# A change to a kernel

A Trainium2 kernel in raw Bass. Each change is traced through the code before it is run; then its result is given, and at the end why.

## The inputs

From the reference program:

~~~python
D_MODEL = 1024
BATCH = 1
SEQ = 512
DEPTH = 1
CHUNK = 64
Q_BLOCK = 128
POOL_WIDTH = D_MODEL // 2
POOL_WINDOWS = (2, 4, 8, 16)
N_POOL_GROUPS = len(POOL_WINDOWS)
POOL_GROUP = POOL_WIDTH // N_POOL_GROUPS
SB_HEAD_DIM = 64
SB_HEADS = (D_MODEL // 2) // SB_HEAD_DIM
SB_WIDTH = SB_HEADS * SB_HEAD_DIM
IN_WIDTH = POOL_WIDTH + 3 * SB_WIDTH
N_BRANCHES = 2
D_FF = 4 * D_MODEL
RMS_EPS = 1e-6
DEPTH_2 = 2
N_META = 16
N_A_LAYERS = DEPTH_2 // 2
N_B_LAYERS = DEPTH_2 - N_A_LAYERS
NORM_EPS = 1e-6
GDN_QK_HEADS = 8
GDN_V_HEADS = 16
GDN_DK = 128
GDN_DV = 128
GDN_CONV = 4
GDN_CHUNK = 64
GDN_QK_W = GDN_QK_HEADS * GDN_DK
GDN_V_W = GDN_V_HEADS * GDN_DV
GDN_CONV_W = 2 * GDN_QK_W + GDN_V_W
GDN_IN_W = GDN_CONV_W + GDN_V_W + 2 * GDN_V_HEADS
MLA_HEADS = 16
MLA_NOPE = 128
MLA_ROPE = 64
MLA_V = 128
MLA_Q_RANK = 256
MLA_KV_RANK = 128
MLA_QK = MLA_NOPE + MLA_ROPE
MLA_V_W = MLA_HEADS * MLA_V
MLA_IN_W = MLA_Q_RANK + MLA_V_W
ROPE_THETA = 10000.0
def setup_inputs(seed=0):
    out = dict(first_inputs(seed))
    for name, value in second_inputs(seed + 1).items():
        if name != "x":
            out[name + "_2"] = value
    return out
def setup_inputs(seed=0):
    import zlib
    import numpy as np
    out = dict(_drawn_inputs(seed))
    spreads = {}
    factors = {'pool_scale': 3.732,
     'b_gate': 8.0,
     'g_post_mix': 3.021,
     'g_pre_mlp': 3.278,
     'g_post_mlp': 3.426,
     'pre_norm_2': 2.696,
     'post_norm_2': 3.822,
     'gdn_out_norm_2': 5.064,
     'kv_norm_2': 5.725,
     'kv_latent_norm_2': 5.904,
     'mla_q_latent_norm_2': 8.0}
    for name, (base, spread) in spreads.items():
        noise = np.random.default_rng([zlib.crc32(name.encode()), seed]).standard_normal(out[name].shape)
        drawn = base * np.exp(spread * noise) if base else spread * noise
        out[name] = __import__('jax').numpy.asarray(drawn.astype(out[name].dtype))
    for name, factor in factors.items():
        out[name] = (out[name] * factor).astype(out[name].dtype)
    return out
~~~

## The kernel

This version passes the check below. Parts that the changes do not touch are left out, as marked.

~~~python
import concourse.bass as bass
import numpy as np
from concourse import mybir
from contextlib import ExitStack
F32 = mybir.dt.float32
FR = mybir.dt.float32r
BF16 = mybir.dt.bfloat16
ALU = mybir.AluOpType
ACT = mybir.ActivationFunctionType
AX = mybir.AxisListType
P = 128
D = 1024
KT = D // P
SEQ, META = 512, 16
T = META + SEQ
# ... lines 16 to 18 left out
AHEAD = 2
NG = 4
HG = 4
CHUNKS = 5
# ... lines 23 to 31 left out
P_KV = P_GDN + 64
P_MLA = P_KV + 5
# ... lines 34 to 55 left out
def build(nc, A, out):
    ctx = ExitStack()
    with ctx:
# ... lines 59 to 76 left out
        HS = sb("h_split", 2 * KT * T, FR)[:].rearrange("p (h k t) -> p h k t", h=2, k=KT)
# ... lines 78 to 82 left out
        F = sb("work", 9408)
        with nc.sbuf_tensor("y_split", [P, 2 * KT * T], FR) as yt:
            Y = yt[:].rearrange("p (h k t) -> p h k t", h=2, k=KT)
        OV = sb("ov", 2 * KT * T)
# ... lines 87 to 92 left out
        PS = ctx.enter_context(nc.psum_tensor("ps", [P, 8, 512], F32))
# ... lines 94 to 126 left out
        cv = (OV[:, 1064:1064 + T], OV[:, 1592:1592 + T])
        ee = (OV[:, 2120:2120 + T], OV[:, 2648:2648 + T])
        l2s = (OV[:, 3176:3176 + T], OV[:, 3704:3704 + T])
        l2r = (OV[:, 4232:4232 + T], OV[:, 4760:4760 + T])
        def quad(t, at):
            return t[:, at:at + 512].rearrange("p (h n) -> p h n", h=HG)
        M = [quad(OV, 512 * c) for c in range(CHUNKS)]
        TN = [quad(OV, 2560 + 512 * c) for c in range(CHUNKS)]
        AT = [quad(OV, 5120 + 512 * c) for c in range(CHUNKS)]
        U = [quad(AX2, 512 * c) for c in range(CHUNKS)]
        S = quad(OV, 7680)
# ... lines 138 to 142 left out
        VB, KD, R, VN, QD, SQO, RO = (quad(OV, 512 * i) for i in range(7))
        SD = quad(OV, 4112)
        zrow = (OV[:, 3584:3584 + T], qs_f[:, 0:T], F[:, 8448:8448 + T], AX2[:, 2560:2560 + T])
        zsig = small[:, 0:T]
        KN = F[:, 4224:4224 + 4 * T].rearrange("p (h t) -> p h t", h=HG)
        QN = F[:, 6336:6336 + 4 * SEQ].rearrange("p (h t) -> p h t", h=HG)
        QR = F[:, 8384:8384 + 2 * SEQ].rearrange("p (h t) -> p h t", h=2)
        VT = OV[:, 4224:4224 + 5 * 512].rearrange("p (c n) -> p c n", c=CHUNKS)
        PR = (OV[:, 0:T], OV[:, T:2 * T])
        PT = tuple(OV[:, 1100 + 640 * i:1740 + 640 * i].rearrange("p (c n) -> p c n", c=CHUNKS)
                   for i in range(2))
        rt = (OV[:, 2400:2400 + T], OV[:, 2930:2930 + T])
        rk = (OV[:, 3600:3600 + T], OV[:, 5000:5000 + T])
        ckv = AUX[:, 0:2 * T].rearrange("p (h t) -> p h t", h=2)
        cq = AUX[:, 2 * T:2 * T + 4 * SEQ].rearrange("p (h k t) -> p h k t", h=2, k=2)
# ... lines 158 to 164 stand in the diff
                sems[name] = ctx.enter_context(nc.semaphore(name))
            return sems[name]
        landed = [sem(f"landed{i}") for i in range(RING)]
        hi_ready = sem("hi_ready")
        lo_ready = sem("lo_ready")
        used = sem("panel_used")
# ... lines 171 to 174 left out
        def turn(p, i, length):
            return p if i is None else p + i * length
        def split_high(act, p, i=None, length=0):
            s = p % RING
            rounds = 16 * (p // RING + 1)
            act.wait_ge(landed[s], rounds if i is None else rounds + i * (16 * length // RING))
            if p >= RING:
                act.wait_ge(used, turn(p - RING + 1, i, length))
            act.activation(wsp[:, s, 0, :], raw[:, s, :], ACT.Copy).then_inc(hi_ready, 1)
        def split_low(pool, p, i=None, length=0):
            s = p % RING
            pool.wait_ge(hi_ready, turn(p + 1, i, length))
            pool.tensor_tensor(wsp[:, s, 1, :], raw[:, s, :], wsp[:, s, 0, :].bitcast(F32),
                               ALU.subtract).then_inc(lo_ready, 1)
# ... lines 189 to 201 left out
        def tile_512(pe, p, b, x, i=None, length=0, x_ready=None, signal=True):
            pe.wait_ge(lo_ready, turn(p + 1, i, length))
            for kt in range(KT):
                if x_ready is not None:
                    pe.wait_ge(*split_ready(x_ready, kt + 1))
                last = mm3(pe, PS[:, b, :], *panel(p, kt), x[:, 0, kt, META:T], x[:, 1, kt, META:T],
                           kt == 0, kt == KT - 1)
            last.then_inc(used, 1)
        def tile_T(pe, p, b, x, i=None, length=0, x_ready=None):
            pe.wait_ge(lo_ready, turn(p + 1, i, length))
# ... lines 212 to 215 left out
            last.then_inc(used, 1)
# ... lines 217 to 262 left out
        def norm_rsqrt(act, tag, N, wide, b=4):
# ... lines 264 to 271 left out
            act.activation(N["rs"], N["rs"], ACT.Exp, scale=-0.5).then_inc(sem("norm_rs"), 1)
# ... lines 273 to 286 left out
        def norm_high(act, tag, N, at):
            for kt in range(KT):
                act.wait_ge(sem("norm_scaled"), nth(tag, kt + 1, among=SPLITS))
                act.activation(at(0, kt), N["tmp"][kt % 2], ACT.Copy).then_inc(sem("norm_hi"), 1)
# ... lines 291 to 308 left out
        REAL, ALL = slice(META, T), slice(0, T)
        def hs(c):
            return lambda part, kt: HS[:, part, kt, c]
        def nth_conv(g, t):
            return gst(g, 12, 16 + t + 1)
        def nth_z(g, t):
            return gst(g, 12, 16 + 8 + t + 1)
        def nth_mz(g, t):
            return gst(g, 4, 16 + 48 + t + 1)
        def clamp(dve, count, buf):
            dve.wait_ge(sem("sig_exp"), count)
            dve.tensor_scalar(buf, buf, BIG, None, ALU.min).then_inc(sem("sig_min"), 1)
        def sigmoid(act, count, buf, out_ap):
            act.wait_ge(sem("sig_min"), count)
            act.activation(buf, buf, ACT.Ln, bias=1.0).then_inc(sem("sig_ln"), 1)
            act.wait_ge(sem("sig_ln"), count)
            act.activation(out_ap, buf, ACT.Exp, scale=-1.0).then_inc(sem("sigmoid"), 1)
# ... lines 326 to 332 left out
        def gst(i, n, k):
            return i * n + k
# ... lines 335 to 362 left out
        def _(pool):
# ... lines 364 to 369 left out
            pool.memset(F[:, 0:KT * SEQ], 0.0).then_inc(sem("acc_zero"), 1)
# ... lines 371 to 375 left out
            with pool.Fori(0, NG) as g:
                for j in range(8):
                    split_low(pool, P_GDN + AHEAD + j, g, 16)
                for c in range(CHUNKS):
# ... lines 380 to 388 left out
                    pool.tensor_tensor(C0[c % 2][0:n, :, 0:n], m,
                                       mats[0:n, LEVEL, 0:n].unsqueeze(1).to_broadcast([n, HG, n]),
                                       ALU.mult).then_inc(sem("g_c0"), 1)
                for s, (l, c) in enumerate(STEPS):
# ... lines 393 to 397 left out
                    pool.tensor_tensor(CL[s % 2][0:n, :, 0:n], M[c][0:n, :, 0:n],
                                       mats[0:n, LEVEL + l, 0:n].unsqueeze(1).to_broadcast([n, HG, n]),
                                       ALU.mult).then_inc(sem("g_cl"), 1)
# ... lines 401 to 411 left out
        def _(act):
            act.preload_act_table_set("natural_log_exp_and_others")
            act.wait_ge(sem("consts_in"), 32)
            act.activation(ones_r[:, 0, :], mats[:, NEG_TRI, :], ACT.Copy).then_inc(sem("const_act"), 1)
            act.activation(ones_r[:, 1, :], mats[:, NEG_ONES, :], ACT.Copy).then_inc(sem("const_act"), 1)
            act.activation(mats_b[:, 0, :], mats[:, IDENT, :], ACT.Copy).then_inc(sem("const_act"), 1)
            act.activation(mats_b[:, 1, :], mats[:, MASK_SB, :], ACT.Copy).then_inc(sem("const_act"), 1)
            act.activation(mats_b[:, 2, :], mats[:, MASK_MLA, :], ACT.Copy).then_inc(sem("const_act"), 1)
# ... lines 420 to 424 left out
            act.activation(wp_s[:, 0, :], wp_raw, ACT.Copy).then_inc(sem("wp_hi"), 1)
            act.activation(wba_s[:, 0, :, :], wba_raw.rearrange("p (k n) -> p k n", k=KT), ACT.Copy)\
               .then_inc(sem("wp_hi"), 1)
            act.activation(wba_all[:, 512:608], mats[:, ONES, 0:96], ACT.Copy).then_inc(sem("wp_hi"), 1)
            norm_rsqrt(act, "n1", N1, False)
            norm_high(act, "n1", N1, hs(REAL))
            for g in range(4):
                split_high(act, P_U + g + AHEAD)
                act.wait_ge(used, P_U + g + 1)
                if g:
                    act.wait_ge(sem("pool_lo"), g)
                act.activation(pa[:, PADC:], PS[:, g % 2, :], ACT.Copy).then_inc(sem("proj_ev"), 1)
# ... lines 437 to 439 left out
                act.activation(pool_c[0], pool_r, ACT.Copy).then_inc(sem("pool_hi"), 1)
                act.wait_ge(sem("pool_scaled"), g + 1)
                act.activation(Y[:, 0, g, REAL], pool_r, ACT.Copy).then_inc(sem("pool_y"), 1)
            with act.Fori(0, 4) as i:
                for j, dst in enumerate((qf, kf, vf)):
                    split_high(act, P_PAIR + AHEAD + j, i, 4)
                    act.wait_ge(used, turn(P_PAIR + j + 1, i, 4))
# ... lines 447 to 451 left out
                for j in range(2):
                    for k in range(4):
# ... lines 454 to 463 left out
                        act.activation(ab, ab, ACT.Exp, scale=-1.0).then_inc(sem("att_e"), 1)
# ... lines 465 to 469 left out
                    if j == 0:
                        act.wait_ge(used, turn(P_PAIR + 4, i, 4))
                        act.activation(ge[0], PS[:, 0, :], ACT.Exp, scale=-1.0, bias=negb[:, bass.ds(i, 1)])\
                           .then_inc(sem("sig_exp"), 1)
                        sigmoid(act, i + 1, ge[0], gates[:, bass.ds(i, 1), :].rearrange("p a t -> p (a t)"))
                    for k in range(4):
                        st = 3 - k
                        act.wait_ge(sem("att_tri"), gst(i, 8, 4 * j + k + 1))
                        act.activation(aprob[:, TRI_OFF[st]:TRI_OFF[st] + SEQ - P * st],
                                       PS[:, 4 + st, P * st:SEQ], ACT.Exp).then_inc(sem("att_p"), 1)
                act.wait_ge(sem("att_pv"), gst(i, 2, 2))
                act.activation(Y[:, 0, bass.ds(4 + i, 1), REAL].rearrange("p a t -> p (a t)"),
                               PS[:, 3, :], ACT.Copy).then_inc(sem("o_hi"), 1)
            with act.Fori(0, 3) as i:
                for j in range(4):
                    b = j % 2
                    split_high(act, P_GATE + AHEAD + j, i, 4)
                    act.wait_ge(used, turn(P_GATE + j + 1, i, 4))
                    act.activation(ge[b], PS[:, b, :], ACT.Exp, scale=-1.0, bias=negb[:, bass.ds(4 + 4 * i + j, 1)])\
                       .then_inc(sem("sig_exp"), 1)
                    sigmoid(act, gst(i, 4, 4 + j + 1), ge[b],
                            gates[:, bass.ds(4 + 4 * i + j, 1), :].rearrange("p a t -> p (a t)"))
            with act.Fori(0, 2) as i:
                for j in range(4):
                    split_high(act, P_BR + AHEAD + j, i, 4)
                    act.wait_ge(sem("br_sum"), gst(i, 4, j + 1))
                    act.activation(HS[:, 0, bass.ds(4 * i + j, 1), REAL].rearrange("p a t -> p (a t)"),
                                   br_a[j % 2], ACT.Copy).then_inc(sem("br_hi"), 1)
# ... lines 498 to 505 left out
            with act.Fori(0, 4) as r:
                for m in range(8):
# ... lines 508 to 510 left out
                    act.wait_ge(used, turn(P_FF + m + 1, r, 16))
# ... lines 512 to 515 left out
                    act.activation(Y[:, 0, m, REAL], relu[b], ACT.Square).then_inc(sem("ff_hi"), 1)
# ... lines 517 to 525 left out
            act.activation(two(ba_f[0:32, :]), PS[0:32, 6:8, 0:HALF], ACT.Copy).then_inc(sem("ba_copy"), 1)
            act.wait_ge(sem("ba_pe"), 1)
            act.activation(ba_e[:, 0, :, :], PS[:, 6, 0:160].rearrange("p (c n) -> p c n", c=CHUNKS)[:, :, 0:16],
                           ACT.Exp, scale=-1.0).then_inc(sem("ba_act"), 1)
            act.activation(al_e, rows_ab[:, 0:16], ACT.Exp).then_inc(sem("ba_act"), 1)
# ... lines 531 to 533 left out
            act.activation(ba_e[:, 2, :, :], ba_e[:, 2, :, :], ACT.Exp, scale=-1.0).then_inc(sem("ba_act"), 1)
# ... lines 535 to 538 left out
            act.activation(sm[:, 2, :, :], gcp[:, :, 0, :], ACT.Copy).then_inc(sem("ba_act"), 1)
            act.activation(sm[:, 5, :, :], gcp[:, :, 1, :], ACT.Exp).then_inc(sem("ba_act"), 1)
            act.wait_ge(sem("ba_act"), 7)
            act.activation(sm[:, 3, :, :], sm[:, 2, :, :], ACT.Exp).then_inc(sem("ba_act"), 1)
            act.wait_ge(sem("ba_dve"), 7)
            act.activation(sm[:, 4, :, :], sm[:, 4, :, :], ACT.Exp).then_inc(sem("ba_act"), 1)
            with act.Fori(0, NG) as g:
                def lnexp(t):
                    sigmoid(act, nth_conv(g, t), ee[t % 2], ee[t % 2])
# ... lines 548 to 552 left out
                def l2_rsqrt(t):
                    c = gst(g, 4, t + 1)
                    act.wait_ge(sem("l2_ps"), c)
                    if t >= 2:
                        act.wait_ge(sem("l2_done"), gst(g, 4, t - 1))
                    act.activation(two(l2r[t % 2]), acc2(4 + 2 * (t % 2)), ACT.Ln, bias=col("eps"))\
                       .then_inc(sem("l2_ln"), 1)
                    act.wait_ge(sem("l2_ln"), c)
                    act.activation(l2r[t % 2], l2r[t % 2], ACT.Exp, scale=-0.5).then_inc(sem("l2_rs"), 1)
                for t in range(8):
                    split_high(act, P_GDN + AHEAD + t, g, 16)
                    act.wait_ge(used, turn(P_GDN + t + 1, g, 16))
                    if t >= 2:
                        act.wait_ge(sem("g_conv"), gst(g, 8, t - 1))
                    act.activation(two(xp[t % 2][:, 3:]), acc2(2 * (t % 2)), ACT.Copy)\
                       .then_inc(sem("g_xp"), 1)
                    if t:
                        lnexp(t - 1)
                    if 3 <= t < 7:
# ... lines 572 to 590 stand in the diff
                    act.wait_ge(sem("g_gr"), at)
                    if c >= 2:
                        act.wait_ge(sem("g_at"), at - 2)
                    for h in range(HG):
                        act.activation(e[0:n, h, 0:n], PS[0:n, c % 2, h * P:h * P + n], ACT.Abs,
# ... lines 596 to 601 stand in the diff
                    level_0(c)
                for s, (l, c) in enumerate(STEPS):
                    n = tokens(c)[1]
                    act.wait_ge(sem("g_q"), gst(g, NS, s + 1))
# ... lines 606 to 611 left out
                    act.activation(QS[s % 2][0:rows, :, start:n],
                                   PS[0:rows, s % 2, :].rearrange("p (h n) -> p h n", h=HG)[:, :, start:n],
                                   ACT.Copy).then_inc(sem("g_qs"), 1)
                def norm_o(c):
# ... lines 616 to 622 left out
                    act.activation(RO[:, :, 0:n], RO[:, :, 0:n], ACT.Exp, scale=-0.5)\
                       .then_inc(sem("g_ro"), 1)
                def exp_z(t):
                    act.wait_ge(sem("z_copy"), gst(g, 4, t + 1))
                    if t:
                        act.wait_ge(sem("z_silu"), gst(g, 4, t))
                    act.activation(zsig, zrow[t], ACT.Exp, scale=-1.0).then_inc(sem("sig_exp"), 1)
                def sigmoid_z(t):
                    sigmoid(act, nth_z(g, t), zsig, zsig)
                def high_y(t):
                    act.wait_ge(sem("z_y"), gst(g, 4, t + 1))
                    act.activation(Y[:, 0, t, :], zrow[t], ACT.Copy).then_inc(sem("z_hi"), 1)
                for c in range(CHUNKS):
# ... lines 636 to 639 left out
                    if c:
# ... lines 641 to 643 left out
                        act.activation(QD[:, :, 0:n], bank(2, n), ACT.Exp).then_inc(sem("g_eg"), 1)
# ... lines 645 to 648 left out
                    act.activation(VN[0:n, :, :], PS[0:n, 3, :].rearrange("p (h n) -> p h n", h=HG),
                                   ACT.Copy).then_inc(sem("g_vns"), 1)
# ... lines 651 to 668 left out
            act.wait_ge(used, P_KV + 1)
# ... lines 670 to 673 left out
            act.activation(rt[0], rt[0], ACT.Exp, scale=-0.5).then_inc(sem("lat_act"), 1)
            act.wait_ge(sem("lat_dve"), 1)
            act.activation(ckv[:, 0, :], rt[1], ACT.Copy).then_inc(sem("lat_act"), 1)
            split_high(act, P_KV + AHEAD + 1)
            split_high(act, P_KV + AHEAD + 2)
            act.wait_ge(used, P_KV + 3)
            norm_high(act, "n5", N2, hs(ALL))
            for t in range(2):
                split_high(act, P_KV + AHEAD + 3 + t)
                act.wait_ge(used, P_KV + 3 + t + 1)
# ... lines 684 to 687 left out
            act.activation(N2r["rs"], N2r["rs"], ACT.Exp, scale=-0.5).then_inc(sem("lat_act"), 1)
            for t in range(2):
                act.wait_ge(sem("lat_dve"), 6 + 2 * t)
                act.activation(cq[:, 0, t, :], N2r["tmp"][t], ACT.Copy).then_inc(sem("lat_act"), 1)
            SCALE = float(192 ** -0.5)
            with act.Fori(0, NG) as g:
                split_high(act, P_MLA + AHEAD, g, 12)
                act.wait_ge(sem("m_kn"), g + 1)
                for h in range(HG):
                    act.activation(two(KN[:, h, :]), acc2(2 * h), ACT.Copy).then_inc(sem("kn_ev"), 1)
                split_high(act, P_MLA + AHEAD + 1, g, 12)
                act.wait_ge(used, turn(P_MLA + 2, g, 12))
                for h in range(HG):
# ... lines 701 to 706 stand in the diff
                        act.wait_ge(sem("m_nmx"), gst(g, 16, u + 1))
                        if u >= 2:
                            act.wait_ge(sem("m_pt"), gst(g, 16, u - 1))
                        if i < 3:
# ... lines 711 to 714 left out
                        act.activation(p_ap, s_ap, ACT.Exp, bias=tiny[:, b:b + 1],
                                       accum_out=tiny[:, 2 + b:3 + b]).then_inc(sem("m_p"), 1)
                    if 1 <= u <= 16:
# ... lines 718 to 720 left out
                        if v >= 2:
                            act.wait_ge(sem("m_o"), gst(g, 16, v - 1))
                        act.activation(PT[b][0:META, 0, :], PS[0:META, 1 + 2 * b, 0:P], ACT.Copy)\
                           .then_inc(sem("m_pt0"), 1)
                    if u >= 2:
                        v = u - 2
                        b, h, i = v % 2, v // 4, v % 4
                        act.wait_ge(sem("m_o"), gst(g, 16, v + 1))
# ... lines 729 to 744 stand in the diff
        @block.vector
        def _(dve):
            def heads(ap, n, w):
                return ap.unsqueeze(2).to_broadcast([n, HG, w])
# ... lines 749 to 760 left out
            dve.tensor_scalar(negb[:, :], cols[:, COL["b_gate"]:COL["b_gate"] + 16], -1.0, None, ALU.mult)\
               .then_inc(sem("negb"), 1)
            dve.wait_ge(sem("wp_hi"), 2)
            dve.tensor_tensor(wp_s[:, 1, :], wp_raw, wp_s[:, 0, :].bitcast(F32), ALU.subtract)\
               .then_inc(sem("wp_lo"), 1)
            dve.tensor_tensor(wba_s[:, 1, :, :], wba_raw.rearrange("p (k n) -> p k n", k=KT),
                              wba_s[:, 0, :, :].bitcast(F32), ALU.subtract).then_inc(sem("wp_lo"), 1)
            norm_apply(dve, "n1", lambda k: X[:, k, REAL], "g_pre_mix", N1, hs(REAL))
# ... lines 769 to 772 left out
            for g in range(4):
# ... lines 774 to 786 left out
                dve.scalar_tensor_tensor(out=pool_r, in0=src[:, PADC:], scalar=1.0 / w, in1=pa[:, PADC:],
                                         op0=ALU.mult, op1=ALU.subtract).then_inc(sem("pool_a"), 1)
# ... lines 789 to 804 left out
            with dve.Fori(0, 4) as i:
                for j in range(2):
                    for k in range(4):
# ... lines 808 to 816 left out
                        dve.tensor_tensor(spl[:, o:o + n], SPF[k % 2][:, 0:n], sph[:, o:o + n].bitcast(F32),
                                          ALU.subtract).then_inc(sem("att_lo"), 1)
# ... lines 819 to 824 left out
                dve.tensor_tensor(Y[:, 1, bass.ds(4 + i, 1), REAL].rearrange("p a t -> p (a t)"), PS[:, 3, :],
                                  Y[:, 0, bass.ds(4 + i, 1), REAL].rearrange("p a t -> p (a t)").bitcast(F32),
                                  ALU.subtract).then_inc(sem("o_lo"), 1)
# ... lines 828 to 830 left out
            dve.wait_ge(sem("sigmoid"), 16)
            with dve.Fori(0, 2) as i:
                for j in range(4):
# ... lines 834 to 836 left out
                    dve.wait_ge(used, turn(P_BR + j + 1, i, 4))
                    dve.tensor_tensor(br_a[b], PS[:, 2 * b, :], gate(0), ALU.mult).then_inc(sem("br_t"), 1)
# ... lines 839 to 848 left out
            with dve.Fori(0, 2) as i:
                for j in range(4):
                    dve.wait_ge(used, turn(P_OUT + j + 1, i, 4))
# ... lines 852 to 858 left out
            with dve.Fori(0, 4) as r:
                for m in range(8):
                    b, c = m % 2, gst(r, 8, m + 1)
                    dve.wait_ge(sem("ff_relu"), c)
                    dve.tensor_tensor(relu2[b], relu[b], relu[b], ALU.mult).then_inc(sem("ff_sq"), 1)
# ... lines 864 to 867 left out
                for m in range(8):
                    dve.wait_ge(used, turn(P_FF + 8 + m + 1, r, 16))
# ... lines 870 to 889 left out
            dve.tensor_tensor(ba_e[:, 1, :, :], ba_e[:, 1, :, :],
                              al_e.unsqueeze(1).to_broadcast([P, CHUNKS, 16]), ALU.mult).then_inc(sem("ba_dve"), 1)
            dve.wait_ge(sem("ba_dve"), 5)
            dve.tensor_scalar(sm[:, 1, :, :], ba_e[:, 1, :, :], -1.0, None, ALU.mult).then_inc(sem("ba_dve"), 1)
# ... lines 894 to 898 left out
            dve.tensor_tensor(sm[:, 3, :, :], sm[:, 3, :, :], sm[:, 0, :, :], ALU.mult).then_inc(sem("ba_dve"), 1)
# ... lines 900 to 903 left out
            with dve.Fori(0, NG) as g:
# ... lines 905 to 912 left out
                def gated(t):
                    dve.wait_ge(sem("sigmoid"), nth_conv(g, t))
                    dve.tensor_tensor(QKV[:, t, :], cv[t % 2], ee[t % 2], ALU.mult).then_inc(sem("g_act"), 1)
                def l2_scale(t):
                    dve.wait_ge(sem("l2_rs"), gst(g, 4, t + 1))
                    dve.wait_ge(sem("g_act"), gst(g, 8, t + 1))
                    dve.scalar_tensor_tensor(out=QKV[:, t, :], in0=QKV[:, t, :],
                                             scalar=float(128 ** -0.5) if t < 2 else 1.0, in1=l2r[t % 2],
                                             op0=ALU.mult, op1=ALU.mult).then_inc(sem("l2_done"), 1)
                for t in range(8):
# ... lines 923 to 926 left out
                    dve.tensor_scalar(y, x[:, 0:T], cwg[:, 4 * t:4 * t + 1], None, ALU.mult)\
                       .then_inc(sem("g_taps"), 1)
                    for k in range(1, 4):
                        dve.wait_ge(sem("g_taps"), gst(g, 24, 3 * t + k))
                        dve.scalar_tensor_tensor(out=y, in0=x[:, k:k + T], scalar=cwg[:, 4 * t + k:4 * t + k + 1],
                                                 in1=y, op0=ALU.mult, op1=ALU.add)\
                           .then_inc(sem("g_taps") if k < 3 else sem("g_conv"), 1)
                    if t:
                        gated(t - 1)
# ... lines 936 to 944 stand in the diff
                    dve.tensor_tensor(TN[c][0:n, :, 0:n], mat_h(IDENT, n), C0[c % 2][0:n, :, 0:n], ALU.subtract)\
                       .then_inc(sem("g_t0"), 1)
                for c in range(CHUNKS):
                    n = tokens(c)[1]
# ... lines 949 to 955 left out
                    dve.tensor_tensor(by_pair(m), pairs(kk[:, 0:2, :], n, n), by_pair(e), ALU.mult)\
                       .then_inc(sem("g_m1"), 1)
                    dve.tensor_tensor(by_pair(a), pairs(kk[:, 2:4, :], n, n), by_pair(e), ALU.mult)\
# ... lines 959 to 964 left out
                for s in range(NS + 1):
# ... lines 966 to 978 left out
                    if s < CHUNKS:
# ... lines 980 to 982 left out
                        dve.tensor_tensor(a, a, mat_h(TRI_U, n), ALU.mult).then_inc(sem("g_at2"), 1)
# ... lines 984 to 997 left out
                def copy_z(t):
                    dve.wait_ge(used, turn(P_GDN + 8 + t + 1, g, 16))
                    dve.tensor_copy(two(zrow[t]), acc2(6)).then_inc(sem("z_copy"), 1)
                def silu_z(t):
                    dve.wait_ge(sem("z_copy"), gst(g, 4, t + 1))
                    dve.wait_ge(sem("sigmoid"), nth_z(g, t))
                    dve.tensor_tensor(zrow[t], zrow[t], zsig, ALU.mult).then_inc(sem("z_silu"), 1)
                def gate_y(t):
                    dve.wait_ge(sem("z_silu"), gst(g, 4, t + 1))
                    dve.wait_ge(sem("g_store"), gst(g, CHUNKS, CHUNKS))
                    dve.scalar_tensor_tensor(out=zrow[t], in0=QKV[:, 4 + t, :], scalar=col("out_norm"),
                                             in1=zrow[t], op0=ALU.mult, op1=ALU.mult).then_inc(sem("z_y"), 1)
                def low_y(t):
                    dve.wait_ge(sem("z_hi"), gst(g, 4, t + 1))
                    dve.tensor_tensor(Y[:, 1, t, :], zrow[t], Y[:, 0, t, :].bitcast(F32), ALU.subtract)\
                       .then_inc(sem("z_lo"), 1)
                for c in range(CHUNKS):
# ... lines 1015 to 1031 left out
                    if c < LATER:
                        if c:
                            dve.wait_ge(sem("g_su"), later)
                        for q in range(2):
                            dve.tensor_tensor(KD[0:n, 2 * q:2 * q + 2, :],
                                              PS[0:n, 0, q * P:(q + 1) * P].unsqueeze(1).to_broadcast([n, 2, P]),
                                              smg[0:n, 4, c, 2 * q:2 * q + 2].unsqueeze(2).to_broadcast([n, 2, P]),
                                              ALU.mult).then_inc(sem("g_kd"), 1)
                    if c:
# ... lines 1041 to 1045 left out
                        dve.tensor_tensor(by_pair(QD[:, :, 0:n]), by_pair(QD[:, :, 0:n]),
                                          pairs(QKV[:, 0:2, o:o + n], P, n), ALU.mult).then_inc(sem("g_qd"), 1)
# ... lines 1048 to 1071 left out
                for m in range(8):
                    if m % 2 == 0:
                        dve.wait_ge(used, turn(P_GDN + 12 + m // 2 + 1, g, 16))
# ... lines 1075 to 1081 left out
            dve.scalar_tensor_tensor(out=two(rt[1]), in0=acc2(0), scalar=col("kv_latent_norm"), in1=two(rt[0]),
                                     op0=ALU.mult, op1=ALU.mult).then_inc(sem("lat_dve"), 1)
# ... lines 1084 to 1086 left out
            dve.wait_ge(used, P_KV + 3)
            dve.tensor_tensor(two(rk[0]), acc2(2), two(rope[:, 0, :]), ALU.mult).then_inc(sem("lat_dve"), 1)
            dve.tensor_tensor(two(rk[1]), acc2(4), two(rope[:, 1, :]), ALU.mult).then_inc(sem("lat_dve"), 1)
# ... lines 1090 to 1092 left out
            for t in range(2):
                dve.wait_ge(sem("lat_act"), 8)
                dve.scalar_tensor_tensor(out=N2r["tmp"][t], in0=PS[:, t, :], scalar=col("q_latent_norm", t),
                                         in1=N2r["rs"], op0=ALU.mult, op1=ALU.mult).then_inc(sem("lat_dve"), 1)
                dve.wait_ge(sem("lat_act"), 9 + t)
                dve.tensor_tensor(cq[:, 1, t, :], N2r["tmp"][t], cq[:, 0, t, :].bitcast(F32), ALU.subtract)\
# ... lines 1099 to 1101 left out
            with dve.Fori(0, NG) as g:
                dve.wait_ge(used, turn(P_MLA + 1, g, 12))
# ... lines 1104 to 1106 left out
                dve.wait_ge(used, turn(P_MLA + 3, g, 12))
                for q in range(2):
                    if q:
                        dve.wait_ge(sem("qr_done"), gst(g, 2, 1))
                    dve.scalar_tensor_tensor(out=rt[0][:, 0:SEQ], in0=PS[:, 1 + q, :], scalar=float(192 ** -0.5),
                                             in1=rope[:, 0, META:T], op0=ALU.mult, op1=ALU.mult)\
                       .then_inc(sem("qr_t"), 1)
                    dve.scalar_tensor_tensor(out=rt[1][:, 0:SEQ], in0=PS[:, 3 + q, :], scalar=float(192 ** -0.5),
                                             in1=rope[:, 1, META:T], op0=ALU.mult, op1=ALU.mult)\
                       .then_inc(sem("qr_t"), 1)
# ... lines 1117 to 1122 stand in the diff
                        dve.wait_ge(sem("m_s"), at)
                        s_ap = PS[:, 4 + 2 * b, 0:META + P * (i + 1)] if i < 3 else acc2(4 + 2 * b)
                        dve.tensor_reduce(tiny[:, 4 + b:5 + b], s_ap, AX.X if i < 3 else AX.XY, ALU.max)\
                           .then_inc(sem("m_mx"), 1)
                        dve.wait_ge(sem("m_mx"), at)
                        dve.tensor_scalar(tiny[:, b:b + 1], tiny[:, 4 + b:5 + b], -1.0, None, ALU.mult)\
# ... lines 1129 to 1133 left out
                        dve.tensor_scalar(PR[b][:, 0:w], PR[b][:, 0:w], tiny[:, 6 + b:7 + b], None, ALU.mult)\
                           .then_inc(sem("m_pn"), 1)
                    if u:
                        v = u - 1
                        b, i = v % 2, v % 4
                        dve.wait_ge(sem("m_pt"), gst(g, 16, v + 1))
                        if v >= 2:
                            dve.wait_ge(sem("m_o"), gst(g, 16, v - 1))
# ... lines 1142 to 1158 stand in the diff
                        dve.wait_ge(used, turn(P_MLA + 7 + m // 2 + 1, g, 12))
                    dve.wait_ge(sem("m_add"), gst(g, 8, m + 1))
                    dve.tensor_tensor(accT[:, m, REAL], accT[:, m, REAL], PS[:, m % 4, :], ALU.add)\
                       .then_inc(sem("m_add"), 1)
            norm_sum(dve, "nD", N2r)
            norm_add(dve, "nD", lambda k: accT[:, k, REAL], "post_norm_1", N2r, REAL)
        @block.tensor
        def _(pe):
# ... lines 1167 to 1176 left out
            for g in range(4):
                if g >= 2:
                    pe.wait_ge(sem("proj_ev"), g - 1)
                tile_512(pe, P_U + g, g % 2, HS, x_ready="n1" if g == 0 else None)
# ... lines 1181 to 1186 left out
            with pe.Fori(0, 4) as i:
                for j in range(3):
                    tile_512(pe, P_PAIR + j, j, HS, i, 4)
# ... lines 1190 to 1229 left out
            with pe.Fori(0, 3) as i:
                for j in range(4):
                    pe.wait_ge(sem("sig_exp"), gst(i, 4, 4 + j - 1))
                    tile_512(pe, P_GATE + j, j % 2, HS, i, 4)
            pe.wait_ge(sem("sig_exp"), 16)
            pe.wait_ge(sem("pool_y_lo"), 4)
            pe.wait_ge(sem("o_lo"), 4)
            with pe.Fori(0, 2) as i:
                for j in range(4):
                    pe.wait_ge(lo_ready, turn(P_BR + j + 1, i, 4))
# ... lines 1240 to 1243 left out
                    last.then_inc(used, 1)
# ... lines 1245 to 1251 left out
            with pe.Fori(0, 4) as r:
                pe.wait_ge(lo_ready, turn(P_FF + 2, r, 16))
                pe.wait_ge(sem("ff_add"), gst(r, 8, 6))
                for kt in range(KT):
                    pe.wait_ge(*split_ready("n2", kt + 1))
                    for m in range(2):
                        last = mm3(pe, PS[:, m, :], *panel(P_FF + m, kt), HS[:, 0, kt, REAL], HS[:, 1, kt, REAL],
                                   kt == 0, kt == KT - 1)
                        if kt == KT - 1:
                            last.then_inc(used, 1)
# ... lines 1262 to 1268 left out
                for m in range(8):
                    if m >= 4:
                        pe.wait_ge(sem("ff_add"), gst(r, 8, 8 + m - 3))
                    pe.wait_ge(lo_ready, turn(P_FF + 8 + m + 1, r, 16))
# ... lines 1273 to 1277 left out
                    last.then_inc(used, 1)
# ... lines 1279 to 1296 left out
            with pe.Fori(0, NG) as g:
                def l2_sum(t):
                    pe.wait_ge(sem("l2_sq"), gst(g, 4, t + 1))
                    if t >= 2:
                        pe.wait_ge(sem("l2_ln"), gst(g, 4, t - 1))
# ... lines 1302 to 1305 left out
                for t in range(8):
# ... lines 1307 to 1310 left out
                    tile_T(pe, P_GDN + t, 2 * (t % 2), HS, g, 16)
# ... lines 1312 to 1314 left out
                def decay_rows(b, c):
                    n = tokens(c)[1]
                    for h in range(HG):
                        last = pe.matmul(quads(b, h, P, n), smg[0:n, 1, c, h:h + 1].to_broadcast([n, P]),
                                         mat(TRI_U, n), start=True, stop=True)
                    return last
                def z_part(t, a, k0=0, k1=KT):
                    if a == 0 and k0 == 0:
                        pe.wait_ge(lo_ready, turn(P_GDN + 8 + t + 1, g, 16))
                        if t:
                            pe.wait_ge(sem("z_copy"), gst(g, 4, t))
                    for kt in range(k0, k1):
                        c = slice(a * HALF, (a + 1) * HALF)
                        last = mm3(pe, PS[:, 6 + a, 0:HALF], *panel(P_GDN + 8 + t, kt),
                                   HS[:, 0, kt, c], HS[:, 1, kt, c], kt == 0, kt == KT - 1)
                    if a == 1 and k1 == KT:
                        last.then_inc(used, 1)
                def level_0(c):
                    n = tokens(c)[1]
                    pe.wait_ge(sem("g_t0"), gst(g, CHUNKS, c + 1))
                    if c >= 2:
                        pe.wait_ge(sem("g_u0"), gst(g, CHUNKS, c - 1))
                    carry_wait(pe, n)
# ... lines 1338 to 1353 stand in the diff
                        pe.wait_ge(sem("g_at"), at - 2)
                    for q in range(2):
                        k = QKV[:, 2 + q, o:o + n]
                        pe.matmul(quads(4 + c % 2, q, n, n), k, k, start=True, stop=True)
                        last = pe.matmul(quads(4 + c % 2, 2 + q, n, n), k, QKV[:, q, o:o + n],
# ... lines 1359 to 1365 stand in the diff
                    level_0(c)
                last_of = {}
                def blocks(l, c):
                    n = tokens(c)[1]
# ... lines 1370 to 1433 left out
                for c in range(CHUNKS):
# ... lines 1435 to 1445 left out
                    if c:
                        if c > 1:
                            pe.wait_ge(sem("g_oln"), at - 2)
                        decay_rows(2, c).then_inc(sem("g_gr2"), 1)
# ... lines 1450 to 1488 left out
                for t in range(4):
                    pe.wait_ge(lo_ready, turn(P_GDN + 12 + t + 1, g, 16))
                    for half in range(2):
# ... lines 1492 to 1494 left out
                        for kt in range(4):
                            if m == 0:
                                pe.wait_ge(sem("z_lo"), gst(g, 4, kt + 1))
                            last = mm3t(pe, 2 * half, *panel(P_GDN + 12 + t, 4 * half + kt), Y, kt,
                                        kt == 0, kt == 3)
                    last.then_inc(used, 1)
# ... lines 1501 to 1504 left out
            for kt in range(KT):
                pe.wait_ge(*split_ready("n4", kt + 1))
                for t in range(3):
                    last = mm3t(pe, 2 * t, *panel(P_KV + t, kt), HS, kt, kt == 0, kt == KT - 1)
                    if kt == KT - 1:
                        last.then_inc(used, 1)
# ... lines 1511 to 1524 left out
            with pe.Fori(0, NG) as g:
                pe.wait_ge(sem("m_add"), gst(g, 8, 8))
                pe.wait_ge(lo_ready, turn(P_MLA + 1, g, 12))
                for h in range(HG):
                    for a in range(2):
                        c = slice(a * HALF, (a + 1) * HALF)
                        last = mm3(pe, PS[:, 2 * h + a, 0:HALF], *panel(P_MLA, h), ckv[:, 0, c], ckv[:, 1, c],
                                   True, True)
                last.then_inc(sem("m_kn"), 1)
                s = P_MLA % RING
# ... lines 1535 to 1539 left out
                last.then_inc(used, 1)
                for q in range(2):
                    pe.wait_ge(lo_ready, turn(P_MLA + 1 + q + 1, g, 12))
# ... lines 1543 to 1545 left out
                    for h in range(HG):
                        b = (5 + h) % 8 if q == 0 else 1 + h
                        if b == 0:
                            pe.wait_ge(sem("v_ev"), gst(g, 5, 1))
                        for kt in range(2):
                            last = mm3(pe, PS[:, b, :], *panel(P_MLA + 1 + q, 2 * h + kt),
                                       cq[:, 0, kt, :], cq[:, 1, kt, :], kt == 0, kt == 1)
# ... lines 1553 to 1558 stand in the diff
                        if u >= 2:
                            pe.wait_ge(sem("m_p"), gst(g, 16, u - 1))
                        o = META + P * i
                        qn, r = QN[:, h, P * i:P * i + P], slice(64 * (h % 2), 64 * (h % 2) + 64)
                        qr = QR[r, h // 2, P * i:P * i + P]
# ... lines 1564 to 1573 left out
                    if 1 <= u <= 16:
# ... lines 1575 to 1577 left out
                        if v >= 2:
                            pe.wait_ge(sem("m_oev"), gst(g, 16, v - 1))
# ... lines 1580 to 1585 left out
                    if u >= 2:
# ... lines 1587 to 1590 left out
                        for c in range(i + 2):
                            n = tokens(c)[1]
                            last = pe.matmul(PS[:, 1 + 2 * b, 256:256 + P], VT[0:n, c, h * P:(h + 1) * P],
                                             PT[b][0:n, c, :], start=c == 0, stop=c == i + 1)
# ... lines 1595 to 1611 stand in the diff
                pe.wait_ge(lo_ready, turn(P_MLA + 12, g, 12))
                pe.wait_ge(sem("m_add"), gst(g, 8, 8 + 8))
                pe.matmul(PS[:, 7, 0:2], panel(P_MLA + 11, 0)[0], cq[:, 0, 0, 0:2],
                          start=True, stop=True).then_inc(used, 1)
# ... lines 1616 to 1710 left out
~~~

## The check

Each version is built for the chip and then run in the instruction-level simulator with its race detector on. The run must end, and the outputs must be finite and agree with the reference within bounds. A version can fail by a data race, a semaphore race, a deadlock, NaN or inf, wrong values, a read of memory that it has not written, or a refusal by the build. The simulator fills memory that was never written with NaN and refuses most reads of bytes that still belong to an earlier tile.

## Change 1, to the kernel above

~~~diff
--- before.py
+++ after.py
@@ -158,7 +158,8 @@
         ba_e = OV[:, 3200:3440].rearrange("p (a c n) -> p a c n", a=3, c=CHUNKS)
         al_e = OV[:, 3440:3456]
         ba_f = OV[:, 3456:3456 + T]
-        zm = (OV[:, 7000:7512], OV[:, 7512:8024])
+        mz = tuple(OV[:, i:i + SEQ] for i in (7000, 7512, 3600, 2400))
+        mzsig = OV[:, 2930:2930 + SEQ]
         sems = {}
         def sem(name):
             if name not in sems:
@@ -572,19 +573,19 @@
                         l2_square(t - 3)
                     if t >= 5:
                         l2_rsqrt(t - 5)
+                    if t == 7:
+                        l2_rsqrt(3)
                     act.wait_ge(sem("g_conv"), gst(g, 8, t + 1))
                     if t >= 2:
                         act.wait_ge(sem("g_act"), gst(g, 8, t - 1))
                     act.activation(ee[t % 2], cv[t % 2], ACT.Exp, scale=-1.0).then_inc(sem("sig_exp"), 1)
-                lnexp(7)
-                l2_rsqrt(3)
                 def bank(b, w, parts=P):
                     return PS[0:parts, b, :].rearrange("p (h n) -> p h n", h=HG)[:, :, 0:w]
                 def level_0(c):
                     n = tokens(c)[1]
                     act.wait_ge(sem("g_u0ps"), gst(g, CHUNKS, c + 1))
                     act.activation(U[c][0:n, :, 0:n], bank(2 + c % 2, n, n), ACT.Copy).then_inc(sem("g_u0"), 1)
-                for c in range(CHUNKS):
+                def decays(c):
                     n = tokens(c)[1]
                     at = gst(g, CHUNKS, c + 1)
                     e = EE[c % 2]
@@ -596,6 +597,10 @@
                                        scale=-1.0, bias=smg[0:n, 2, c, h:h + 1]).then_inc(sem("g_eabs"), 1)
                     act.wait_ge(sem("g_eabs"), gst(g, CHUNKS * HG, (c + 1) * HG))
                     act.activation(e[0:n, :, 0:n], e[0:n, :, 0:n], ACT.Exp, scale=-1.0).then_inc(sem("g_e"), 1)
+                decays(0)
+                lnexp(7)
+                for c in range(1, CHUNKS):
+                    decays(c)
                     if c >= 3:
                         level_0(c - 3)
                 for c in range(CHUNKS - 3, CHUNKS):
@@ -701,6 +706,15 @@
                     act.activation(QN[:, h, :], PS[:, (5 + h) % 8, :], ACT.Copy, scale=SCALE)\
                        .then_inc(sem("qn_ev"), 1)
                 split_high(act, P_MLA + AHEAD + 2, g, 12)
+                for t in range(4):
+                    split_high(act, P_MLA + AHEAD + 3 + t, g, 12)
+                    act.wait_ge(sem("z_copy"), gst(g, 4, 16 + t + 1))
+                    if t:
+                        act.wait_ge(sem("z_silu"), gst(g, 4, 16 + t))
+                    act.activation(mzsig, mz[t], ACT.Exp, scale=-1.0).then_inc(sem("sig_exp"), 1)
+                    sigmoid(act, nth_mz(g, t), mzsig, mzsig)
+                for t in range(2):
+                    split_high(act, P_MLA + AHEAD + 7 + t, g, 12)
                 for u in range(18):
                     if u < 16:
                         b, i = u % 2, u % 4
@@ -729,16 +743,11 @@
                         act.activation(QN[:, h, P * i:P * i + P], PS[:, 1 + 2 * b, 256:256 + P], ACT.Copy)\
                            .then_inc(sem("m_oev"), 1)
                 for t in range(4):
-                    split_high(act, P_MLA + AHEAD + 3 + t, g, 12)
-                    c = gst(g, 4, t + 1)
-                    act.wait_ge(used, turn(P_MLA + 3 + t + 1, g, 12))
-                    if t >= 2:
-                        act.wait_ge(sem("z_lo"), gst(g, 4, 16 + t - 1))
-                    act.activation(zm[t % 2], PS[:, t % 2, :], ACT.Exp, scale=-1.0).then_inc(sem("sig_exp"), 1)
-                    sigmoid(act, nth_mz(g, t), zm[t % 2], zm[t % 2])
-                    act.wait_ge(sem("z_y"), 16 + c)
-                    act.activation(Y[:, 0, t, REAL], zm[t % 2], ACT.Copy).then_inc(sem("z_hi"), 1)
-                for t in range(5):
+                    act.wait_ge(sem("z_y"), gst(g, 4, 16 + t + 1))
+                    if t == 0:
+                        act.wait_ge(sem("m_o"), gst(g, 16, 16))
+                    act.activation(Y[:, 0, t, REAL], mz[t], ACT.Copy).then_inc(sem("z_hi"), 1)
+                for t in range(2, 5):
                     split_high(act, P_MLA + AHEAD + 7 + t, g, 12)
             norm_squares(act, "nD", lambda k: accT[:, k, REAL], N2r, ready=lambda k: (sem("m_add"), 8 * (NG + 1)))
             norm_rsqrt(act, "nD", N2r, False)
@@ -936,9 +945,9 @@
                     clamp(dve, nth_conv(g, t), ee[t % 2])
                     if t >= 6:
                         l2_scale(t - 6)
-                gated(7)
                 l2_scale(2)
                 l2_scale(3)
+                gated(7)
                 def level_0(c):
                     n = tokens(c)[1]
                     dve.wait_ge(sem("g_c0"), gst(g, CHUNKS, c + 1))
@@ -1117,6 +1126,23 @@
                     dve.wait_ge(sem("qr_t"), gst(g, 4, 2 * q + 2))
                     dve.tensor_tensor(QR[:, q, :], rt[0][:, 0:SEQ], rt[1][:, 0:SEQ], ALU.add)\
                        .then_inc(sem("qr_done"), 1)
+                def silu_z(t):
+                    dve.wait_ge(sem("sigmoid"), nth_mz(g, t))
+                    dve.tensor_tensor(mz[t], mz[t], mzsig, ALU.mult).then_inc(sem("z_silu"), 1)
+                def gate_y(t):
+                    dve.wait_ge(sem("z_silu"), gst(g, 4, 16 + t + 1))
+                    dve.wait_ge(sem("m_oev"), gst(g, 16, 4 * t + 4))
+                    dve.tensor_tensor(mz[t], QN[:, t, :], mz[t], ALU.mult).then_inc(sem("z_y"), 1)
+                for t in range(4):
+                    dve.wait_ge(used, turn(P_MLA + 3 + t + 1, g, 12))
+                    if t == 0:
+                        dve.wait_ge(sem("qr_done"), gst(g, 2, 2))
+                    dve.tensor_copy(mz[t], PS[:, 5 + t % 2, :]).then_inc(sem("z_copy"), 1)
+                    dve.wait_ge(sem("z_copy"), gst(g, 4, 16 + t + 1))
+                    if t:
+                        silu_z(t - 1)
+                    clamp(dve, nth_mz(g, t), mzsig)
+                silu_z(3)
                 for u in range(17):
                     if u < 16:
                         b, i, at = u % 2, u % 4, gst(g, 16, u + 1)
@@ -1142,17 +1168,12 @@
                         dve.tensor_copy(PT[b][:, 1:i + 2, :],
                                         PS[:, 2 * b, 0:P * (i + 1)].rearrange("p (c n) -> p c n", n=P))\
                            .then_inc(sem("m_pts"), 1)
+                    if u in (6, 10, 14):
+                        gate_y(u // 4 - 1)
+                gate_y(3)
                 for t in range(4):
-                    b, c = t % 2, gst(g, 4, t + 1)
-                    clamp(dve, nth_mz(g, t), zm[b])
-                    dve.wait_ge(sem("sigmoid"), nth_mz(g, t))
-                    dve.tensor_tensor(zm[b], PS[:, b, :], zm[b], ALU.mult).then_inc(sem("z_silu"), 1)
-                    dve.wait_ge(sem("z_silu"), 16 + c)
-                    if t == 0:
-                        dve.wait_ge(sem("m_oev"), gst(g, 16, 16))
-                    dve.tensor_tensor(zm[b], QN[:, t, :], zm[b], ALU.mult).then_inc(sem("z_y"), 1)
-                    dve.wait_ge(sem("z_hi"), 16 + c)
-                    dve.tensor_tensor(Y[:, 1, t, REAL], zm[b], Y[:, 0, t, REAL].bitcast(F32), ALU.subtract)\
+                    dve.wait_ge(sem("z_hi"), gst(g, 4, 16 + t + 1))
+                    dve.tensor_tensor(Y[:, 1, t, REAL], mz[t], Y[:, 0, t, REAL].bitcast(F32), ALU.subtract)\
                        .then_inc(sem("z_lo"), 1)
                 for m in range(8):
                     if m % 2 == 0:
@@ -1338,16 +1359,18 @@
                     for h in range(HG):
                         last = pe.transpose(quads(2 + c % 2, h, n, n), TN[c][0:n, h, 0:n], mat(IDENT, n))
                     last.then_inc(sem("g_u0ps"), 1)
-                pe.wait_ge(sem("l2_ln"), gst(g, 4, 4))
                 pe.wait_ge(sem("g_xp"), gst(g, 8, 8))
                 for c in range(CHUNKS):
                     o, n = tokens(c)
                     at = gst(g, CHUNKS, c + 1)
                     if c >= 2:
                         pe.wait_ge(sem("g_eabs"), gst(g, CHUNKS * HG, (c - 1) * HG))
-                    decay_rows(c % 2, c).then_inc(sem("g_gr"), 1)
+                    if c != 1:
+                        decay_rows(c % 2, c).then_inc(sem("g_gr"), 1)
                     if c == 0:
-                        z_part(0, 0, 0, 4)
+                        decay_rows(1, 1).then_inc(sem("g_gr"), 1)
+                        pe.wait_ge(sem("l2_ln"), gst(g, 4, 4))
+                        z_part(0, 0, 0, 6)
                         pe.wait_ge(sem("l2_done"), gst(g, 4, 4))
                     if c >= 2:
                         pe.wait_ge(sem("g_m1"), at - 2)
@@ -1359,7 +1382,7 @@
                                          start=True, stop=True)
                     last.then_inc(sem("g_kk"), 1)
                     if c >= 1:
-                        z_part(0, *((0, 4, 8), (1, 0, 3), (1, 3, 6), (1, 6, 8))[c - 1])
+                        z_part(0, *((0, 6, 8), (1, 0, 3), (1, 3, 6), (1, 6, 8))[c - 1])
                     if c >= 3:
                         level_0(c - 3)
                 for c in range(CHUNKS - 3, CHUNKS):
@@ -1553,6 +1576,11 @@
                     last.then_inc(used, 1)
                 pe.wait_ge(sem("qn_ev"), gst(g, 4, 4))
                 pe.wait_ge(sem("qr_done"), gst(g, 2, 2))
+                for t in range(4):
+                    if t >= 2:
+                        pe.wait_ge(sem("z_copy"), gst(g, 4, 16 + t - 1))
+                    tile_512(pe, P_MLA + 3 + t, 5 + t % 2, HS, g, 12)
+                pe.wait_ge(sem("z_copy"), gst(g, 4, 16 + 4))
                 for u in range(18):
                     if u < 16:
                         h, i, b = u // 4, u % 4, u % 2
@@ -1595,17 +1623,14 @@
                         last.then_inc(sem("m_o"), 1)
                 pe.wait_ge(sem("m_oev"), gst(g, 16, 16))
                 for t in range(4):
-                    if t >= 2:
-                        pe.wait_ge(sem("z_silu"), gst(g, 4, 16 + t - 1))
-                    tile_512(pe, P_MLA + 3 + t, t % 2, HS, g, 12)
-                pe.wait_ge(sem("z_lo"), gst(g, 4, 16 + 4))
-                for t in range(4):
                     pe.wait_ge(lo_ready, turn(P_MLA + 7 + t + 1, g, 12))
                     for half in range(2):
                         m = 2 * t + half
                         if m >= 4:
                             pe.wait_ge(sem("m_add"), gst(g, 8, 8 + m - 3))
                         for kt in range(4):
+                            if m == 0:
+                                pe.wait_ge(sem("z_lo"), gst(g, 4, 16 + kt + 1))
                             last = mm3(pe, PS[:, m % 4, :], *panel(P_MLA + 7 + t, 4 * half + kt),
                                        Y[:, 0, kt, REAL], Y[:, 1, kt, REAL], kt == 0, kt == 3)
                     last.then_inc(used, 1)
~~~

### Trace

**Step 1. Hunks in diff order.**
- `zm` (two rows) becomes `mz`, four rows in OV at 7000, 7512, 3600 and 2400, plus `mzsig` at 2930.
- ACT, GDN loop: `l2_rsqrt(3)` moves into trip t == 7, ahead of that trip's `sig_exp`. `decays(0)` moves ahead of `lnexp(7)`. Semaphores: `l2_ps`, `l2_done`, `l2_ln`, `l2_rs`, `g_conv`, `sig_exp`, `g_gr`, `g_e`.
- ACT, MLA loop: the gate's exp and sigmoid move before the attention loop and use `mzsig`. Two of the five later splits move up as well.
- ACT, MLA tail: the `Y` high copies stay, with waits on `z_y` and `m_o`, and after them the other three of the five later splits.
- DVE, GDN: `gated(7)` moves after `l2_scale(2)` and `l2_scale(3)`.
- DVE, MLA: new `silu_z`, `gate_y` and a `z_copy` loop over PSUM banks 5 and 6; `gate_y` calls at u = 6, 10, 14 and the end; the tail shrinks to low copies.
- PE, GDN: the `l2_ln` wait moves behind two decay tiles in banks 0 and 1; `z_part` is cut 6/2 instead of 4/4.
- PE, MLA: gate tiles move before attention, into banks 5 and 6; `z_lo` waits become per `kt`.

**Step 2. The moved `l2_rsqrt(3)` on ACT.** The function's own lines, for argument 3 and g = 0: `c = gst(g, 4, t + 1)` gives 4; it waits `l2_ps` >= 4; then `if t >= 2: act.wait_ge(sem("l2_done"), gst(g, 4, t - 1))` gives `l2_done` >= 2. The argument shadows the loop's t, so the value is 2.

ACT's trip t = 7 now reads: split, `used` wait, `g_conv` wait, `g_xp` copy, `lnexp(6)`, `l2_rsqrt(2)` (from `t >= 5`), `l2_rsqrt(3)`, wait `g_conv` >= 8, wait `g_act` >= 6, and the Exp with `.then_inc(sem("sig_exp"), 1)`.

Question: can `l2_done` reach 2 before ACT issues that Exp?

**Step 3. Who increments `l2_done`.** The only printed increment is in the DVE's `l2_scale`: `op0=ALU.mult, op1=ALU.mult).then_inc(sem("l2_done"), 1)`. Its calls are `l2_scale(t - 6)` under `if t >= 6`, giving arguments 0 and 1 at t = 6 and 7, then `l2_scale(2)` and `l2_scale(3)` after the loop. That is four per g, matching the four that `gst(g, 4, ...)` assumes, so no hidden fifth call fits the counts. Value 2 therefore requires `l2_scale(1)`, in DVE trip t = 7.

**Step 4. DVE order in trips 6 and 7.** The body is: taps, `gated(t - 1)`, `clamp(dve, nth_conv(g, t), ee[t % 2])`, then `if t >= 6: l2_scale(t - 6)`.
- Trip 6: `clamp` waits `sig_exp` >= nth_conv(0, 6) = 16 + 7 = 23. `l2_scale(0)` follows and needs `l2_rs` >= 1, given by ACT's `l2_rsqrt(0)` at t = 5. `l2_done` becomes 1.
- Trip 7: `gated(6)` needs `sigmoid` >= 23, which `lnexp(6)` on ACT supplies at t = 7. Then `clamp` waits `sig_exp` >= nth_conv(0, 7) = 24. Only after it comes `l2_scale(1)`.

**Step 5. Can `sig_exp` already be 24?** Before the GDN loop the gates give 4 + 12 = 16, which the constant 16 in `nth_conv` agrees with. ACT's conversion trips 0 to 6 add 7, so 23. The z exps of this g come after the loop on ACT. The 24th increment is ACT's Exp of t = 7, which sits behind `l2_rsqrt(3)`.

The chain closes on itself: ACT waits `l2_done` >= 2, which needs DVE's `l2_scale(1)`; DVE is at `clamp(7)` waiting for `sig_exp` >= 24; that Exp is later on ACT's own stream. Each engine has one instruction stream and, as the PSUM page of the Trainium skill says, the ScalarE and VectorE queues are strict FIFO, so neither can slip past its wait. Before the change `l2_rsqrt(3)` stood after `lnexp(7)`, thus after the t = 7 Exp.

**Step 6. Does `l2_rsqrt(2)` suffer the same?** It needs `l2_done` >= 1, from `l2_scale(0)` in DVE trip 6, whose `clamp` wants 23. ACT issued that Exp in its own trip 6. This one passes; only argument 3 is caught. No race in timing can avoid it: the first g trip meets it on every schedule, since `l2_done` starts at 0.

**Step 7. PE and the decay tiles.** `decay_rows(0)` and `(1)` write banks 0 and 1 after `g_xp` >= 8, so the tile_T sums, whose copies pass through `acc2(2 * (t % 2))`, have been read out. `z_part` writes banks 6 and 7, last read by the Ln of `l2_rsqrt(3)`; `l2_ln` >= 4 still stands before it. The 6/2 cut covers kt 0 to 7 once. `EE` has its address in left-out lines, so its overlap with `ee[1]` cannot be tested here.

**Step 8. DVE's `gated(7)` move.** `l2_scale(2)` and `(3)` need `l2_rs` 3 and 4 and `g_act` 3 and 4, the latter given by trips up to 4. Neither needs `gated(7)`, so this reordering alone makes no cycle.

**Step 9. MLA counters and memory.** `z_copy`, `z_silu`, `z_y` and `z_hi` enter at 16 from four GDN trips of four; the added 16 agrees. `nth_mz` starts at 16 + 48 = 64, and conv plus z add 12 per g, 48 in all. `mz[3]` covers 2400:2912 and `mzsig` 2930:3442, over `rt`; DVE waits `qr_done` of this g before its first copy, and ACT's first write to `mzsig` follows `z_copy`. PT[1] ends at 2380 and VT starts at 4224, so the attention buffers do not meet `mz`.

**Step 10. MLA banks and order.** Tile t uses bank 5 + t % 2; tile 2 waits `z_copy` 17 at g = 0, so bank 5 has been read. `qn_ev` frees the query banks first. `clamp` of t + 1 waits `sig_exp`, and ACT issues that Exp only after `z_silu` of t; DVE issues `silu_z(t)` before that clamp, so this chain runs. `gate_y(0)` at u = 6 needs `m_oev` >= 4: ACT's copy of v = 3 comes in its trip u = 5, so no cycle appears in the printed lines. The split run-ahead depends on RING, which is left out.

**Step 11. Weighing.** The GDN cycle of steps 2 to 5 is met in g = 0, long before the MLA code, and holds on every schedule. The forecast is that ACT and DVE stall for ever, with PE and Pool behind them. Possible overlaps involving `EE` rank below it, because `decays(0)` is never reached.

Verdict before the run: it deadlocks (chance of passing: 3 in 100).

### Result

The version deadlocked.

~~~text
DeadlockException: Deadlock detected!
simulate(): machine quiescent with 10 timeline(s) still parked — deadlock:
  Core 0: ACT waits for DVE, DVE waits for ACT.
  The program has branches, so an instruction said to be still to come may never run.
  Core 0: ACT is stuck at I-1526 (Activation, kernel.py:559): l2_done (Sem174) is 1 and must be >= 2. DVE I-3287 (TensorScalarPtr, kernel.py:928) adds 1 on each pass of its loop, and DVE is stuck in that loop at I-3310; 3 more instructions would add to it.
  Core 0: DVE is stuck at I-3310 (TensorScalarPtr, kernel.py:321): sig_exp (Sem146) is 23 and must be >= 24. ACT I-1356 (Activation, kernel.py:581) adds 1 on each pass of its loop, and ACT is stuck in that loop at I-1526; 15 more instructions would add to it.
  Core 0: PL is stuck at I-261 (TensorTensor, kernel.py:385): g_m1 (Sem116) is 0 and must be >= 1. DVE I-3334 (TensorTensor, kernel.py:965) would add 1, but comes 13 instructions after I-3310, where DVE is stuck; 4 more instructions would add to it.
  Core 0: PE is stuck at I-6169 (RegisterAlu, just before kernel.py:191): l2_ln (Sem172) is 3 and must be >= 4. ACT I-1463 (Act
~~~

## Trying a fix

Step 5 found it. ACT at I-1526 is the `l2_done` >= 2 wait of `l2_rsqrt(3)`; DVE at I-3310 is `clamp(7)`, with `sig_exp` at 23 of 24. With DVE's order as it stands, that call must follow the t = 7 Exp; after the loop it still precedes `decays(0)`.

~~~diff
--- before.py
+++ after.py
@@ -574,10 +574,9 @@
                     if t >= 5:
                         l2_rsqrt(t - 5)
-                    if t == 7:
-                        l2_rsqrt(3)
                     act.wait_ge(sem("g_conv"), gst(g, 8, t + 1))
                     if t >= 2:
                         act.wait_ge(sem("g_act"), gst(g, 8, t - 1))
                     act.activation(ee[t % 2], cv[t % 2], ACT.Exp, scale=-1.0).then_inc(sem("sig_exp"), 1)
+                l2_rsqrt(3)
                 def bank(b, w, parts=P):
                     return PS[0:parts, b, :].rearrange("p (h n) -> p h n", h=HG)[:, :, 0:w]
~~~

The Exp brings `sig_exp` to 24, `clamp(7)` and `l2_scale(1)` run, and `l2_done` reaches 2 before `l2_rsqrt(3)` needs it. Its `l2_rs` then frees `l2_scale(3)`, while `decays(0)` needs only `g_gr` 1 from PE. Every count stays the same. The remaining risk is a second fault hidden so far: the address of `EE` and the run-ahead set by `RING` rest on left-out lines. The printed MLA waits form no cycle, so a pass is likely. Chance of passing: 80 in 100.

The patched version passed the check.

The run confirms that the whole patched version runs to its end with right values, though not on a chip. The patch cures the cycle without an added wait. It gives up starting `l2_rsqrt(3)` before the last trip's Exp, but keeps it ahead of `decays(0)` and `lnexp(7)`. The code also shows a place on DVE: `l2_scale(t - 6)` ahead of `clamp`. The other hunks were not tested alone.

## Why change 1 failed

The deciding rule: each engine meets its waits in program order, so a wait must not stand ahead of an increment that its own producer needs first. Before the change the call stood after the loop, past the last Exp, and that placement protected it. The Trainium skill's page on hangs names unsatisfiable waits as a cause, so a chip would hang too (not run).

The trace in hindsight. The forecast of a deadlock was right, and steps 2 to 5 decided it. Step 11's "with PE and Pool behind them" agrees with the message, which shows PE stuck on `l2_ln` and PL on `g_m1`.

Two doubts rested on left-out lines: the address of `EE` in step 7, and RING in step 10. The failing run does not reach the MLA code. The patched version passes with `decays(0)` still ahead of `lnexp(7)` and the MLA lines unchanged, which settles both for the simulator only. No second fault showed.

To carry over. When a call that waits is moved earlier on one engine, list the increments that this engine now issues after it. Then check that the producer of the awaited count does not stand, on its own engine, behind a wait that needs one of them, directly or through a further engine.
